# A change to a kernel

A Trainium2 kernel in raw Bass for eight cores. Each change is traced through the code before it is run; then its result is given, and at the end why.

## The inputs

From the reference program:

~~~python
D_MODEL = 1024
BATCH = 1
SEQ = 1024
DEPTH = 1
CHUNK = 64
D_MIX = D_MODEL
D_CONV = D_MIX // 2
CONV_WIDTH = 3
N_HEADS = 8
HEAD_DIM = (D_MIX - D_CONV) // N_HEADS
D_ATTN = N_HEADS * HEAD_DIM
ROT_DIM = HEAD_DIM // 4
ROPE_THETA = 500000.0
IDX_HEADS = 4
IDX_DIM = 64
IDX_ROT_DIM = IDX_DIM // 4
INDEX_TOPK = 256
Q_BLOCK = 128
EPS = 1e-6
SPLIT_SIZES = (
    D_CONV, D_CONV, D_CONV, D_CONV,
    D_ATTN, D_ATTN, D_ATTN, D_ATTN,
    IDX_HEADS * IDX_DIM, IDX_DIM, IDX_HEADS,
)
PROJ_DIM = sum(SPLIT_SIZES)
kernel_name = "hybrid_shortconv_dsa_sandwich"
_drawn_inputs = setup_inputs
def setup_inputs(seed: int = 0) -> dict:
    key = jax.random.key(seed)
    ks = jax.random.split(key, 7)
    x = jax.random.normal(ks[0], (BATCH, SEQ, D_MODEL), jnp.float32)
    norm_pre_g = 1.0 + 0.05 * jax.random.normal(ks[1], (DEPTH, D_MODEL), jnp.float32)
    w_in = jax.random.normal(ks[2], (DEPTH, D_MODEL, PROJ_DIM), jnp.float32) * (D_MODEL ** -0.5)
    conv_w = jax.random.normal(ks[3], (DEPTH, CONV_WIDTH, D_CONV), jnp.float32) * (CONV_WIDTH ** -0.5)
    w_out = jax.random.normal(ks[4], (DEPTH, D_MIX, D_MODEL), jnp.float32) * (D_MIX ** -0.5)
    norm_post_g = 1.0 + 0.05 * jax.random.normal(ks[5], (DEPTH, D_MODEL), jnp.float32)
    return {"x": x, "norm_pre_g": norm_pre_g, "w_in": w_in, "conv_w": conv_w,
            "w_out": w_out, "norm_post_g": norm_post_g}
def setup_inputs(seed=0):
    import zlib
    import numpy as np
    out = dict(_drawn_inputs(seed))
    spreads = {}
    factors = {}
    for name, (base, spread) in spreads.items():
        noise = np.random.default_rng([zlib.crc32(name.encode()), seed]).standard_normal(out[name].shape)
        drawn = base * np.exp(spread * noise) if base else spread * noise
        out[name] = __import__('jax').numpy.asarray(drawn.astype(out[name].dtype))
    for name, factor in factors.items():
        out[name] = (out[name] * factor).astype(out[name].dtype)
    return out
~~~

## The kernel

This version passes the check below. Parts that the changes do not touch are left out, as marked.

~~~python
from contextlib import ExitStack
import numpy as np
import concourse.bass as bass
from concourse import mybir
F32 = mybir.dt.float32
F32R = mybir.dt.float32r
BF16 = mybir.dt.bfloat16
F16 = mybir.dt.float16
I32 = mybir.dt.int32
I16 = mybir.dt.int16
U16 = mybir.dt.uint16
ALU = mybir.AluOpType
ACT = mybir.ActivationFunctionType
CORES = 8
BLOCK_OF_CORE = (0, 3, 4, 7, 1, 2, 5, 6)
P = 128
SEQ, DM = 1024, 1024
TILES = SEQ // P
KB = DM // P
HALF = 512
CHUNK = 64
TOPK = 256
HEADS, HD = 8, 64
IH = 4
ROT = 16
RH = ROT // 2
DC = 512
CB = DC // P
TAPS = 3
HALO = TAPS - 1
OWN = P + HALO
IQC = IH * HD + IH
PAIRS = HEADS // 2
BIG = 3.0e38
REFUSE = -3.3895314e38
EPS = 1e-6
SCALE = HD ** -0.5
IDX_SCALE = (HD ** -0.5) * (IH ** -0.5)
BITS = 16
RANK0 = 2.0 * TOPK
OVER = 4.0 * SEQ
WARM_UP = 9
K_UNITS = (0, 1, 2, 6)
Q_BLOCK, H_BLOCK, C_BLOCK, ZA_BLOCK, ZC_BLOCK, B_BLOCK = range(6)
BLOCK_COL = {"q": 4 * DC, "h": 0, "c": 2 * DC, "zc": 3 * DC, "b": DC, "za": 7 * DC}
Q_UNITS = (3, 4, 5, 7)
V_UNITS = tuple(range(8, 12))
OWN_UNITS = {0: Q_UNITS, **{b: tuple(range(8 + 4 * b, 12 + 4 * b)) for b in range(1, 6)}}
OUT_UNITS = tuple(range(32, 40))
CONV_UNITS = OWN_UNITS[H_BLOCK] + OWN_UNITS[C_BLOCK]
PLAIN_UNITS = (OWN_UNITS[ZC_BLOCK][2], OWN_UNITS[ZC_BLOCK][3])
WHOLE_UNITS = CONV_UNITS + PLAIN_UNITS
RING = 5
PLACES = (0, 1, 2, 3, 4, 0, 1, 3, 2, 4, 0, 3)
FIRST_TAIL = CONV_UNITS[-1] + 1
CONV_PLACES = (1, 2, 4, 0)
TAIL_PLACES = (6, 3, 1, 2, 4, 0, 5)
FIRST = 2 * P
def parts(*widths):
    at = [sum(widths[:n]) for n in range(len(widths) + 1)]
    return [slice(a, b) for a, b in zip(at, at[1:])]
GAIN_A, X_A, KI_A, W_A = parts(KB, HALF, HD, FIRST)
X_B, KI_B, W_B = parts(HALF, 3 * HD, FIRST)
KI_PARTS = (slice(0, 1), slice(1, 4), slice(4, 8))
def steps(text):
    names = [(word.rstrip(".0123456789"), word) for word in text.split()]
    return [(name, *(int(n) for n in word[len(name):].split(".") if n)) for name, word in names]
SP_STEPS = steps("""w20 w14 w15 w16 w17 w18 w19 w21 w22 w23 w24 w25 w26 w27 w28 w29 w30 w31 w32 w33 w34 w35 w36 w37 xr w38 w39""")
PE_STEPS = steps("""W1.0 W1.1 W1.2 W1.3 W2.0 W2.1 W2.2 W2.3 S0 W3.0 W3.1 S1 T0 W3.2 W3.3 T1 O0 W4.0 W4.1 S2 T2 O1 W4.2 W4.3 T3 O2
W5.0 W5.1 S3 W5.2 T4 W5.3 O3 T5 Y O4 F0 F1 T6 O5 F2 T7 F3 O6 F4 O7 F5 G0 G1""")
ACT_STEPS = steps("""h21 h22 h23 h24 e0 e1 h25 t0 e2 ta e3 t1 g0 g1 o0 h28 t2 o1 e4 g2 h29 e5 tc t3 g3 o2 h30 h31 h32 h33 e6 g4 g5
t4 e7 o3 h34 t5 h35 o4 g6 h36 t6 h37 o5 g7 h38 t7 h39 o6 o7""")
DVE_STEPS = steps("""u m0 m1 m2 p0 m3 r0 r1 ga p1 o0 r2 m4 p2 r3 o1 m5 gz p3 r4 o2 r5 m6 m7 p4 gb o3 r6 yq p5 o4 p6 r7 o5 p7 o6 o7""")
POOL_UNITS = tuple(n for n in range(20, 40) if n not in PLAIN_UNITS)
CONV_AFTER = 25
TASKS = {3: ["P"], 7: ["R4", "R5"], 8: ["R6", "R7"], 10: ["B"], 17: ["Q", "V0"], 18: ["V1"], 19: ["V2"], 21: ["V3"],
         24: ["V4"], 27: ["V5"], 28: ["H20"], 30: ["V6"], 31: ["V7"]}
V_BANK = (2, 5, 6, 0, 1, 3, 4, 7)
IDX_BANKS = (2, 5, 6)
K_BANK = (3, 5, 0, 3)
CONV_BANK = {H_BLOCK: 0, C_BLOCK: 4}
LOGITS = [(h, n) for h in range(IH) for n in range(2)]
def build(nc, t_in, out):
    ctx = ExitStack()
    base = [(nc.sbuf_base + 63) // 64 * 64]
    size = {F32: 4, F32R: 4, BF16: 2, F16: 2, I32: 4}
    def place(name, shape, dt, at=None):
        n = (size[dt] * int(np.prod(shape[1:])) + 31) // 32 * 32
        off = base[0] if at is None else at
        if at is None:
            base[0] += n
        assert off + n <= nc.sbuf_usable_end, (name, off, n, nc.sbuf_usable_end)
        return nc.alloc_sbuf_tensor_at(name, shape, dt, offset=off), off, off + n
    def sem(name):
        return ctx.enter_context(nc.semaphore(name))
    with ctx:
        xh, X, _ = place("xh", [P, KB, SEQ], F32R)
        xl, o_xl, x_end = place("xl", [P, KB, SEQ], F32R)
        xraw, _, _ = place("xraw", [P, KB, SEQ], F32, o_xl)
        KH, o_KH, _ = place("KH", [P, PAIRS, SEQ], F32R)
        KL, o_KL, _ = place("KL", [P, PAIRS, SEQ], F32R)
        rotG, _, _ = place("rotG", [P, SEQ], F32, o_KH + (PAIRS - 1) * 4 * SEQ)
        rotX, _, _ = place("rotX", [P, SEQ], F32, o_KH + (PAIRS - 2) * 4 * SEQ)
        Kf, _, _ = place("Kf", [P, PAIRS, SEQ], F32, o_KL)
        rows = [place(f"rows{t}", [P, DM], F32, (o_KH if t < 4 else o_KL) + 4 * DM * (t % 4))[0] for t in range(TILES)]
        VP, o_V, _ = place("VP", [P, TILES, HEADS, 2, HD], F32R)
        wlo, o_wlo, _ = place("wlo", [P, RING, 2 * HALF], F32R)
        wraw, _, _ = place("wraw", [P, RING, 2 * HALF], F32, o_wlo)
        whi, o_whi, _ = place("whi", [P, RING, 2 * HALF], F32R)
        whi_raw, _, _ = place("whi_raw", [P, RING, 2 * HALF], F32, o_whi)
        ident, _, _ = place("ident", [P, P], F32)
        ones, _, _ = place("ones", [P, P], F32)
        rbc, o_rbc, _ = place("rbc", [P, SEQ], F32)
        bias, _, o_high = place("bias", [P, SEQ], BF16, o_rbc)
        mE, _, _ = place("mE", [P, SEQ], BF16, o_rbc)
        mC, _, _ = place("mC", [P, SEQ], F16, o_high)
        junk_low, _, _ = place("junk_low", [P, SEQ], BF16, o_high)
        xo, o_xo, _ = place("xo", [P, 2, KB, P], F32R)
        xoh, xol = xo[:, 0, :, :], xo[:, 1, :, :]
        xg, _, _ = place("xg", [P, KB, OWN], F32)
        rotC, o_rot, _ = place("rotC", [P, SEQ], F32)
        rotS, _, _ = place("rotS", [P, SEQ], F32)
        QTh, _, _ = place("QTh", [P, PAIRS, P], F32R)
        QTl, _, _ = place("QTl", [P, PAIRS, P], F32R)
        key, o_key, _ = place("key", [P, SEQ], F32)
        kd, o_kd, _ = place("kd", [P, SEQ], F32)
        junk_high, _, _ = place("junk_high", [P, SEQ], BF16, o_kd)
        first_a, _, e = place("first_a", [P, W_A.stop], F32, o_key)
        first_b, _, e = place("first_b", [P, W_B.stop], F32, e)
        assert e <= o_kd + 4 * SEQ
        gain = first_a[:, GAIN_A]
        kt, _, _ = place("kt", [P, SEQ], I32, o_kd)
        adm2, _, _ = place("adm2", [P, SEQ], F32, o_kd)
        more = ((o_key, o_kd), (o_rot, o_rot + 4 * SEQ))
        more_raw = [place(f"more_raw{a}", [P, 2 * HALF], F32, o)[0] for a, (o, _) in enumerate(more)]
        more_lo = [place(f"more_lo{a}", [P, 2 * HALF], F32R, o)[0] for a, (o, _) in enumerate(more)]
        more_hi = [place(f"more_hi{a}", [P, 2 * HALF], F32R, o)[0] for a, (_, o) in enumerate(more)]
        def small(name, n):
            return place(name, [P, n], F32)[0]
        gp = small("gp", KB)
        taps, _, _ = place("taps", [P, CB, TAPS], F32)
        r2_diag, r2b = small("r2_diag", OWN), small("r2b", OWN)
        cosq, sinq = small("cosq", RH), small("sinq", RH)
        stdT, rstd = small("stdT", TILES), small("rstd", TILES)
        ssT = small("ssT", TILES)
        own = rstd[:, TILES - 1:TILES]
        half_rstd, half_rstd2, halo_rstd2 = small("half_rstd", 1), small("half_rstd2", 1), small("halo_rstd2", 1)
        eps, zero = small("eps", 1), small("zero", 1)
        wI = small("wI", IH)
        cnt, below, ge, cm, cand = (small(n, 1) for n in ("cnt", "below", "ge", "cm", "cand"))
        need, minus = small("need", 1), small("minus", 1)
        nmax, rsum, rinv = small("nmax", HEADS), small("rsum", HEADS), small("rinv", HEADS)
        sso, stdo, rstdo = small("sso", 4), small("stdo", 1), small("rstdo", 1)
        r1, r2 = small("r1", HEADS * RH), small("r2", HEADS * RH)
        wi2, _, e = place("wi2", [P, KB, P], F32R, o_V)
        kiraw, _, e = place("kiraw", [P, 4, HD], F32, e)
        iqh, o_iqh, e = place("iqh", [P, KB, IQC], F32R, e)
        iql, o_iql, e = place("iql", [P, KB, IQC], F32R, e)
        iqraw, _, _ = place("iqraw", [P, KB, IQC], F32, o_iql)
        kk, o_kk, e = place("kk", [P, SEQ], F32, e)
        assert e <= o_V + (TILES - 1) * 2 * 4 * DC
        kc, _, _ = place("kc", [P, SEQ], F32, o_kd)
        kiH, _, e = place("kiH", [P, SEQ], F32R, o_V)
        adm, _, e = place("adm", [P, SEQ], F32, e)
        qiH, _, e = place("qiH", [P, IH, P], F32R, e)
        qiL, o_qiL, e = place("qiL", [P, IH, P], F32R, e)
        iq, _, e = place("iq", [P, (IH + 1) * HD], F32, e)
        last_v = o_V + (TILES - 1) * 2 * 4 * DC
        assert e <= o_kk
        ks, _, _ = place("ks", [P, SEQ], F32, last_v)
        qs, _, _ = place("qs", [P, DC], F32, last_v)
        Pr, o_Pr, e = place("Pr", [P, 3, SEQ], F32, X)
        PT, o_PT, e = place("PT", [P, 2, TILES, 2, P], F32R, e)
        hT, _, e = place("hT", [P, CB, OWN], F32, e)
        u, _, e = place("u", [P, CB, OWN], F32, e)
        cv, _, e = place("cv", [P, CB, P], F32, e)
        cv1, _, e = place("cv1", [P, CB, P], F32, e)
        cv2, _, e = place("cv2", [P, CB, P], F32, e)
        tz, _, e = place("tz", [P, DC], F32, e)
        gz, _, e = place("gz", [P, DC], F32, e)
        ga, _, e = place("ga", [P, DC], F32, e)
        yf, _, e = place("yf", [P, PAIRS, P], F32, e)
        other, _, e = place("other", [P, 3, P], F32, e)
        yTh, _, e = place("yTh", [P, KB, P], F32R, e)
        yTl, _, e = place("yTl", [P, KB, P], F32R, e)
        assert e <= x_end
        over, _, _ = place("over", [P, SEQ], F32, o_Pr + 4 * SEQ)
# ... lines 188 to 191 left out
        banks = ctx.enter_context(nc.psum_tensor("banks", [P, 8, HALF], F32))
        pb = [banks[:, b, :] for b in range(8)]
        names = """gp_loaded ki_tables_loaded rope_loaded tables_loaded xg_loaded xo_loaded adm_loaded adm2_loaded taps_loaded xr_loaded gP_loaded
            wi_first ki_swapped stored consts_ready ident_ready x_hi x_lo wi_hi wi_lo iqw_hi iqw_lo
            w_hi w_lo v_w_hi xg_ready row_squares first_hi first_lo std_ready rstd_ready
# ... lines 197 to 201 left out
        S = {n: sem(n) for n in names}
# ... lines 203 to 210 left out
        def v_parts(t):
            return VP[:, t, :, 0, :], VP[:, t, :, 1, :]
        def s_bank(a):
            return 2 if a == 1 else 5 * (a % 2)
        def v_psum(t):
            return pb[V_BANK[t]].rearrange("p (a d) -> p a d", d=HD)
        def k_bank(b, n):
            return pb[K_BANK[b] + n]
        def ki_part(a):
            raw = (first_a[:, KI_A], first_b[:, KI_B])[a].rearrange("p (k d) -> p k d", d=HD) if a < 2 else kiraw[:]
            return raw, wi2[:, KI_PARTS[a], 0:HD], wi2[:, KI_PARTS[a], HD:P]
        def first_w(a):
            raw = (first_a[:, W_A], first_b[:, W_B])[a]
            return raw, whi[:, 0, a * FIRST:(a + 1) * FIRST], wlo[:, 0, a * FIRST:(a + 1) * FIRST]
        x_first = first_a[:, X_A], first_b[:, X_B]
        rest = slice(2 * FIRST, 2 * HALF)
        def junk_of(step):
            return junk_high if step < BITS else junk_low
        block = ctx.enter_context(nc.Block())
        def released(n):
            if n in K_UNITS:
                half, second = divmod(K_UNITS.index(n), 2)
                return (S["k_psum"], 4 * half + 4) if second else (S["k_half"], half + 1)
            if n in V_UNITS:
                return (S["v_unit"], n - V_UNITS[0] + 1) if n < V_UNITS[-1] else (S["v_psum"], TILES)
            if n in OUT_UNITS:
                return S["out_unit"], n - OUT_UNITS[0] + 1
            b, j = next((b, us.index(n)) for b, us in OWN_UNITS.items() if n in us)
            return (S["own_unit"], 3 * b + j + 1) if j < 3 else (S["own_psum"], b + 1)
        def place_of(n):
            if n in CONV_UNITS:
                return CONV_PLACES[CONV_UNITS.index(n) // 2]
            return PLACES[n] if n < len(PLACES) else TAIL_PLACES[(n - FIRST_TAIL) % len(TAIL_PLACES)]
        def in_hi_half(n):
            return n in CONV_UNITS and CONV_UNITS.index(n) % 2 == 1
        def unit_raw(n):
            a = place_of(n)
            if in_hi_half(n):
                return whi_raw[:, a, :]
            return wraw[:, a, :] if a < RING else more_raw[a - RING][:]
        def unit_lo(n):
            a = place_of(n)
            return wlo[:, a, :] if a < RING else more_lo[a - RING][:]
        def unit_hi(n):
            a = place_of(n)
            return whi[:, a, :] if a < RING else more_hi[a - RING][:]
        def unit_is_hi(n):
            if n in V_UNITS:
                return S["v_w_hi"], n - V_UNITS[0] + 1
            return S["w_hi"], sum(1 for m in range(n + 1) if m not in WHOLE_UNITS + V_UNITS)
        def unit_is_split(n):
            return S["w_lo"], sum(1 for m in range(n + 1) if m not in WHOLE_UNITS)
        def unit_arrived(n):
            if in_hi_half(n):
                return second_loaded[place_of(n)], 16
            return unit_loaded[place_of(n)], 16 * sum(1 for m in range(n + 1) if place_of(m) == place_of(n) and not in_hi_half(m))
# ... lines 267 to 281 left out
        def _(sp):
            def load_unit(n):
                if place_of(n) >= RING and n < FIRST_TAIL + len(TAIL_PLACES):
                    sp.wait_ge(*((S["bias_ready"], 1) if place_of(n) == RING else (S["k_rope"], 3)))
                elif n >= RING:
                    before = CONV_UNITS[0] if n in CONV_UNITS else n
                    sp.wait_ge(*released(max(m for m in range(before) if place_of(m) == place_of(n))))
                sp.dma_start(unit_raw(n), t_in["units"][n]).then_inc(unit_arrived(n)[0], 16)
            def load_x(k):
                sp.dma_start(xraw[:, k, :], t_in["xT"][k]).then_inc(x_loaded[k], 16)
            with nc.allow_non_contiguous_dma(reason="small tables"):
                def load_rows(t):
                    sp.dma_start(rows[t][:], t_in["x_rows"][t * P:(t + 1) * P, :]).then_inc(row_loaded[t], 16)
# ... lines 295 to 325 left out
                def gather_k(b):
                    sp.wait_ge(S["k_raw"], 2 * b + 2)
                    for r in range(2):
                        to, of = 2 * ROT * b + ROT * r, HD * r
                        sp.dma_start(rotG[to:to + ROT, :], Kf[of:of + ROT, b, :]).then_inc(S["k_gathered"], 16)
                        sp.dma_start(rotX[to:to + RH, :], Kf[of + RH:of + ROT, b, :]).then_inc(S["k_gathered"], 16)
                        sp.dma_start(rotX[to + RH:to + ROT, :], Kf[of:of + RH, b, :]).then_inc(S["k_gathered"], 16)
                def scatter_k(b):
                    sp.wait_ge(S["k_rope"], 3)
                    for r in range(2):
                        of, to = 2 * ROT * b + ROT * r, HD * r
                        sp.dma_start(Kf[to:to + ROT, b, :], rotG[of:of + ROT, :]).then_inc(k_back[b], 16)
                gather_k(0)
                gather_k(1)
                load_unit(8)
                load_unit(7)
                load_unit(9)
                load_unit(10)
                for a, table in enumerate((rotC, rotS)):
                    sp.dma_start(table[ROT:P, :], t_in["rot"][a][ROT:P, :]).then_inc(S["tables_loaded"], 16)
                load_unit(11)
                sp.dma_start(xg[:], t_in["own_T"]).then_inc(S["xg_loaded"], 16)
                sp.dma_start(taps[:], t_in["taps"]).then_inc(S["taps_loaded"], 16)
                sp.wait_ge(S["x_lo"], KB + 2)
                for a, x in enumerate((xh, xl)):
                    sp.dma_start(xo[:, a, :, :].bitcast(F32), x[:, :, SEQ - P:SEQ].bitcast(F32)).then_inc(S["xo_loaded"], 16)
                gather_k(2)
                gather_k(3)
                load_unit(12)
                load_unit(13)
                for b in range(PAIRS):
                    scatter_k(b)
                sp.wait_ge(S["search_step"], 2)
                sp.dma_start(adm2[:], t_in["admit"]).then_inc(S["adm2_loaded"], 16)
                for kind, *at in SP_STEPS:
                    if kind == "w":
                        load_unit(at[0])
                    if kind == "xr":
                        sp.wait_ge(S["own_psum"], 6)
                        sp.dma_start(xr[:], t_in["x_rows"][SEQ - P:SEQ, :]).then_inc(S["xr_loaded"], 16)
                        sp.dma_start(gP[:], t_in["post_gains"].to_broadcast((P, DM))).then_inc(S["gP_loaded"], 16)
                sp.wait_ge(S["out_ready"], 1)
                sp.dma_start(out[:, 0:HALF], oS[:, 0:HALF]).then_inc(S["stored"], 16)
                sp.wait_ge(S["stored"], 32)
        @block.gpsimd
        def _(pool):
            g = nc.gpsimd
            g.memset(ident[:], 0.0).then_inc(S["ident_ready"], 1)
            g.memset(ones[:], 1.0)
            g.memset(eps[:], EPS)
            g.memset(zero[:], 0.0).then_inc(S["consts_ready"], 1)
            pool.wait_ge(S["ident_ready"], 1)
            g.affine_select(out=ident[:], in_=ident[:], compare_op=ALU.not_equal, fill=1.0, base=0,
                            pattern=[[-1, P]], channel_multiplier=1).then_inc(S["ident_ready"], 1)
            def split_unit(n):
                pool.wait_ge(*unit_is_hi(n))
                g.tensor_tensor(unit_lo(n), unit_raw(n), unit_hi(n).bitcast(F32), ALU.subtract).then_inc(S["w_lo"], 1)
            pool.wait_ge(*unit_is_hi(0))
            g.tensor_tensor(wlo[:, 0, rest], wraw[:, 0, rest], whi[:, 0, rest].bitcast(F32), ALU.subtract).then_inc(S["w_lo"], 1)
            split_unit(1)
            def rotate_k():
                pool.wait_ge(S["ki_tables_loaded"], 32)
                pool.wait_ge(S["tables_loaded"], 32)
                pool.wait_ge(S["k_gathered"], 16 * 6 * PAIRS)
                g.tensor_tensor(rotX[:], rotX[:], rotS[:], ALU.mult).then_inc(S["k_rope"], 1)
                g.tensor_tensor(rotG[:], rotG[:], rotC[:], ALU.mult).then_inc(S["k_rope"], 1)
                pool.wait_ge(S["k_rope"], 2)
                g.tensor_tensor(rotG[:], rotG[:], rotX[:], ALU.add).then_inc(S["k_rope"], 1)
            def split_k(b):
                if b == 0:
                    for back in k_back:
                        pool.wait_ge(back, 32)
                g.tensor_scalar(KH[:, b, :], Kf[:, b, :], 1.0, None, ALU.mult).then_inc(S["k_hi"], 1)
                pool.wait_ge(S["k_hi"], b + 1)
                g.tensor_tensor(KL[:, b, :], Kf[:, b, :], KH[:, b, :].bitcast(F32), ALU.subtract).then_inc(S["k_lo"], 1)
            n = K_UNITS[2]
            pool.wait_ge(S["k2_hi"], 1)
            g.tensor_tensor(unit_lo(n)[:, 0:HALF], unit_raw(n)[:, 0:HALF], unit_hi(n)[:, 0:HALF].bitcast(F32), ALU.subtract).then_inc(S["k2_lo"], 1)
            pool.wait_ge(*unit_is_hi(n))
            g.tensor_tensor(unit_lo(n)[:, HALF:], unit_raw(n)[:, HALF:], unit_hi(n)[:, HALF:].bitcast(F32), ALU.subtract).then_inc(S["w_lo"], 1)
            pool.wait_ge(S["ki_rope"], 3)
            for n in range(2):
                cols = slice(n * HALF, (n + 1) * HALF)
                g.tensor_scalar(kiH[0:HD, cols], kk[0:HD, cols], 1.0, None, ALU.mult).then_inc(S["ki_hi"], 1)
            pool.wait_ge(S["ki_lo"], 2)
            for n in range(3, 10):
                split_unit(n)
            for n in (10, 11):
                pool.wait_ge(*unit_arrived(n))
                g.tensor_scalar(unit_hi(n), unit_raw(n), 1.0, None, ALU.mult).then_inc(S["v_w_hi"], 1)
                split_unit(n)
            pool.wait_ge(S["rope_loaded"], 32)
            pool.wait_ge(S["iq_rope"], 6)
            pool.wait_ge(S["q_ready"], 1)
            rotate(pool, g, qs[:], HEADS, S["q_rope"])
            pool.wait_ge(S["xg_loaded"], 16)
            pool.wait_ge(S["gp_loaded"], 16)
            g.tensor_tensor(xg[:], xg[:], gp[:].unsqueeze(2).to_broadcast((P, KB, OWN)), ALU.mult).then_inc(S["xg_ready"], 1)
            rotate_k()
            for b in range(PAIRS):
                split_k(b)
            def convolve():
                done = S["conv_step"]
                pool.wait_ge(S["taps_loaded"], 16)
                pool.wait_ge(S["u_ready"], 1)
                for tap, to in ((2, cv), (1, cv1), (0, cv2)):
                    g.tensor_tensor(to[:], u[:, :, tap:tap + P], taps[:, :, tap:tap + 1].to_broadcast((P, CB, P)), ALU.mult).then_inc(done, 1)
                pool.wait_ge(done, 2)
                g.tensor_tensor(cv[:], cv[:], cv1[:], ALU.add).then_inc(done, 1)
                pool.wait_ge(done, 4)
                g.tensor_tensor(cv[:], cv[:], cv2[:], ALU.add).then_inc(done, 1)
            for n in POOL_UNITS:
                if n == POOL_UNITS[1]:
                    pool.wait_ge(S["bias_ready"], 1)
                split_unit(n)
                if n == CONV_AFTER:
                    convolve()
        @block.tensor
        def _(pe):
            mm = nc.tensor.matmul
            def three(acc, lh, ll, rh, rl_, first, last):
                mm(acc, lh, rh, start=first, stop=False)
                mm(acc, lh, rl_, start=False, stop=False)
                return mm(acc, ll, rh, start=False, stop=last)
            def k_job(cb, n, k, unit, kk_):
                wh = unit_hi(unit).rearrange("p (k c) -> p k c", k=4)[:, kk_, (cb % 2) * P:(cb % 2 + 1) * P]
                wl = unit_lo(unit).rearrange("p (k c) -> p k c", k=4)[:, kk_, (cb % 2) * P:(cb % 2 + 1) * P]
                cols = slice(n * HALF, (n + 1) * HALF)
                return three(k_bank(cb, n), wh, wl, xh[:, k, cols], xl[:, k, cols], k == 0, k == KB - 1)
            pe.wait_ge(S["ident_ready"], 2)
            for _ in range(WARM_UP):
                mm(pb[7][:, 0:P], ident[:], ident[:], start=True, stop=True)
            pe.wait_ge(S["wi_lo"], 1)
            for n in range(2):
                cols = slice(n * HALF, (n + 1) * HALF)
                w_hi = [whi[:, 0, cb * P:(cb + 1) * P] for cb in range(2)]
                w_lo = [wlo[:, 0, cb * P:(cb + 1) * P] for cb in range(2)]
                pe.wait_ge(S["x_hi"], n + 1)
                mm(pb[n], wi2[:, 0, :], xh[:, 0, cols], start=True, stop=False)
                pe.wait_ge(S["first_hi"], 1)
                for cb in range(2):
                    mm(k_bank(cb, n), w_hi[cb], xh[:, 0, cols], start=True, stop=False)
                pe.wait_ge(S["x_lo"], n + 1)
                mm(pb[n], wi2[:, 0, :], xl[:, 0, cols], start=False, stop=False)
                for cb in range(2):
                    mm(k_bank(cb, n), w_hi[cb], xl[:, 0, cols], start=False, stop=False)
                pe.wait_ge(S["first_lo"], 1)
                for cb in range(2):
                    mm(k_bank(cb, n), w_lo[cb], xh[:, 0, cols], start=False, stop=False)
            for k in range(1, KB):
                if k in (1, 4):
                    pe.wait_ge(S["wi_lo"], 2 if k == 1 else 3)
                for n in range(2):
                    pe.wait_ge(S["x_lo"], 2 * k + n + 1 if k < 2 else k + 3)
                    cols = slice(n * HALF, (n + 1) * HALF)
                    mm(pb[n], wi2[:, k, :], xh[:, k, cols], start=False, stop=False)
                    i = mm(pb[n], wi2[:, k, :], xl[:, k, cols], start=False, stop=(k == KB - 1))
                    if k == KB - 1:
                        i.then_inc(S["ki_psum"], 1)
                if k == 1:
                    pe.wait_ge(S["first_lo"], 2)
                if k in (2, 4):
                    pe.wait_ge(*unit_is_split(k // 4))
                for cb in range(2):
                    for n in range(2):
                        i = k_job(cb, n, k, k // 4, k % 4)
                        if k == KB - 1:
                            i.then_inc(S["k_psum"], 1)
                        elif k == 3 and cb == n == 1:
                            i.then_inc(S["k_half"], 1)
            own_cols = slice(SEQ - P, SEQ)
            for k in range(KB):
                if k % 4 == 0:
                    pe.wait_ge(S["iqw_lo"], k // 4 + 1)
                acc = pb[2][:, 0:IQC]
                i = three(acc, xh[:, k, own_cols], xl[:, k, own_cols], iqh[:, k, :], iql[:, k, :], k == 0, k == KB - 1)
            i.then_inc(S["iq_psum"], 1)
            def own_unit(b, j, bank):
                n = OWN_UNITS[b][j]
                pe.wait_ge(*unit_is_split(n))
                hi, lo = unit_hi(n), unit_lo(n)
                for kk_ in range(2):
                    k = 2 * j + kk_
                    cols = slice(kk_ * HALF, (kk_ + 1) * HALF)
                    x_hi, x_lo = (xh[:, k, own_cols], xl[:, k, own_cols]) if b == Q_BLOCK else (xoh[:, k, :], xol[:, k, :])
                    i = three(pb[bank], x_hi, x_lo, hi[:, cols], lo[:, cols], k == 0, k == KB - 1)
                i.then_inc(S["own_unit"] if j < 3 else S["own_psum"], 1)
            def plain_unit(b, j, bank):
                n = OWN_UNITS[b][j]
                pe.wait_ge(*unit_arrived(n))
                for kk_ in range(2):
                    k = 2 * j + kk_
                    i = mm(pb[bank], xg[:, k, HALO:OWN], unit_raw(n)[:, kk_ * HALF:(kk_ + 1) * HALF], start=(k == 0), stop=(k == KB - 1))
                i.then_inc(S["own_unit"] if j < 3 else S["own_psum"], 1)
            def conv_unit(b, j):
                n = OWN_UNITS[b][j]
                pe.wait_ge(*unit_arrived(n))
                for k in (2 * j, 2 * j + 1):
                    for cb in range(CB):
                        cols = slice((k % 2) * HALF + cb * P, (k % 2) * HALF + (cb + 1) * P)
                        i = mm(pb[CONV_BANK[b] + cb][:, 0:OWN], unit_raw(n)[:, cols], xg[:, k, :], start=(k == 0), stop=(k == KB - 1))
                i.then_inc(S["own_unit"] if j < 3 else S["own_psum"], 1)
            def k_second(k, cb):
                unit = K_UNITS[2 + k // 4]
                if k == 0:
                    pe.wait_ge(S["k2_lo"], 1)
                if k in (2, 4):
                    pe.wait_ge(*unit_is_split(unit))
                for n in range(2):
                    if k == 0:
                        pe.wait_ge(S["ki_sum"] if cb == 2 else S["k_raw"], n + 1)
                    i = k_job(cb, n, k, unit, k % 4)
                    if k == KB - 1:
                        i.then_inc(S["k_psum"], 1)
                    elif k == 3 and cb == 3 and n == 1:
                        i.then_inc(S["k_half"], 1)
            def norm_rows():
                pe.wait_ge(S["consts_ready"], 1)
                pe.wait_ge(S["rstd_ready"], 1)
                for n, b in enumerate((7, 2)):
                    if b == 2:
                        pe.wait_ge(S["iq_ready"], 1)
                    for t in range(4):
                        i = nc.tensor.transpose(pb[b][:, t * P:(t + 1) * P], rstd[:, 4 * n + t:4 * n + t + 1].to_broadcast((P, P)), ident[:])
                    i.then_inc(S["rbc_psum"], 1)
            def logits(j):
                h, n = LOGITS[j]
                if j >= 3:
                    pe.wait_ge(S["key_step"], j - 2)
                cols = slice(n * HALF, (n + 1) * HALF)
                mm(pb[IDX_BANKS[j % 3]], qiH[:, h, :], kiH[:, cols], start=True, stop=False)
                mm(pb[IDX_BANKS[j % 3]], qiL[:, h, :], kiH[:, cols], start=False, stop=True).then_inc(S["logit_psum"], 1)
# ... lines 558 to 627 left out
            for kind, *at in PE_STEPS:
                a = at[0] if at else None
                if kind == "W":
# ... lines 631 to 634 left out
                    if a == C_BLOCK and j == 0:
                        pe.wait_ge(S["v_lo"], TILES)
                    if a == ZA_BLOCK and j == 0:
                        pe.wait_ge(S["u_ready"], 1)
                        pe.wait_ge(S["xo_loaded"], 32)
                    if a == ZC_BLOCK and j == 0:
                        pe.wait_ge(S["gated"], 1)
                    if a == B_BLOCK and j == 0:
# ... lines 643 to 645 left out
                    else:
                        (plain_unit if OWN_UNITS[a][j] in PLAIN_UNITS else own_unit)(a, j, 7)
                if kind == "S":
                    if a == 0:
# ... lines 650 to 716 left out
        def _(act):
            A = nc.scalar.activation
            def round_unit(n):
                act.wait_ge(*unit_arrived(n))
                if n == K_UNITS[2]:
                    A(unit_hi(n)[:, 0:HALF], unit_raw(n)[:, 0:HALF], ACT.Copy).then_inc(S["k2_hi"], 1)
                    A(unit_hi(n)[:, HALF:], unit_raw(n)[:, HALF:], ACT.Copy).then_inc(S["w_hi"], 1)
                    return
                A(unit_hi(n), unit_raw(n), ACT.Copy).then_inc(S["v_w_hi"] if n in V_UNITS else S["w_hi"], 1)
            nc.scalar.preload_act_table(ACT.Sqrt)
            def round_ki(a):
                raw, hi, _ = ki_part(a)
                A(hi, raw, ACT.Copy).then_inc(S["wi_hi"], 1)
            def round_first(a):
                raw, hi, _ = first_w(a)
                A(hi, raw, ACT.Copy).then_inc(S["first_hi"], 1)
            def round_x(k, raw, cols):
                A(xh[:, k, cols], raw, ACT.Copy, scale=gain[:, k:k + 1]).then_inc(S["x_hi"], 1)
            def square_rows(t):
                act.wait_ge(row_loaded[t], 16)
                A(rows[t][:], rows[t][:], ACT.Square, accum_out=ssT[:, t:t + 1]).then_inc(S["row_squares"], 1)
            half = [slice(n * HALF, (n + 1) * HALF) for n in range(2)]
            act.wait_ge(first_loaded[0], 16)
            round_x(0, x_first[0], half[0])
            round_first(0)
            act.wait_ge(first_loaded[1], 16)
            round_x(0, x_first[1], half[1])
            round_ki(1)
            round_first(1)
            act.wait_ge(x_loaded[1], 16)
            for n in range(2):
                round_x(1, xraw[:, 1, half[n]], half[n])
            act.wait_ge(*unit_arrived(0))
            A(whi[:, 0, rest], wraw[:, 0, rest], ACT.Copy).then_inc(S["w_hi"], 1)
            for k in range(2, KB):
                act.wait_ge(x_loaded[k], 16)
                round_x(k, xraw[:, k, :], slice(0, SEQ))
                if k == 3:
                    act.wait_ge(ki_w_loaded, 16)
                    round_ki(2)
                    round_unit(1)
            for t in range(4):
                square_rows(t)
            for a in range(2):
                act.wait_ge(iq_w_loaded[a], 16)
                A(iqh[:, 4 * a:4 * a + 4, :], iqraw[:, 4 * a:4 * a + 4, :], ACT.Copy).then_inc(S["iqw_hi"], 1)
            round_unit(2)
            for n in range(2):
                act.wait_ge(S["ki_psum"], n + 1)
                A(ks[0:HD, half[n]], pb[n][HD:P, :], ACT.Copy).then_inc(S["ki_tmp"], 1)
            square_rows(4)
            for t in range(5, TILES):
                square_rows(t)
            act.wait_ge(S["consts_ready"], 1)
            act.wait_ge(S["row_squares"], TILES)
            A(stdT[:], ssT[:], ACT.Sqrt, bias=eps[:], scale=1.0 / DM).then_inc(S["std_ready"], 1)
            act.wait_ge(S["iq_psum"], 1)
            act.wait_ge(S["rstd_ready"], 1)
            A(iq[:, 0:IH * HD], pb[2][:, 0:IH * HD], ACT.Copy, scale=own)
            A(wI[:], pb[2][:, IH * HD:IQC], ACT.Copy, scale=own).then_inc(S["iq_ready"], 1)
            for n, b in enumerate((7, 2)):
                act.wait_ge(S["rbc_psum"], n + 1)
                A(rbc[:, half[n]], pb[b], ACT.Copy).then_inc(S["rbc_ready"], 1)
            round_unit(3)
            act.wait_ge(S["qiT_psum"], 1)
            A(qiH[0:HD, :, :].rearrange("p h s -> p (h s)"), pb[2][0:HD, :], ACT.Copy).then_inc(S["qi_hi"], 1)
            act.wait_ge(S["qi_hi"], 1)
            A(qiH[HD:P, :, :], qiH[0:HD, :, :].bitcast(F32), ACT.Copy).then_inc(S["qi_hi"], 1)
            nc.scalar.preload_act_table(ACT.Exp)
            for j, (h, n) in enumerate(LOGITS):
                act.wait_ge(S["logit_psum"], j + 1)
                A(pb[IDX_BANKS[j % 3]], pb[IDX_BANKS[j % 3]], ACT.Relu, scale=IDX_SCALE).then_inc(S["relu_ready"], 1)
                if j == 2:
                    round_unit(4)
                if j == 5:
                    round_unit(5)
                    round_unit(6)
            for n in (7, 8, 9):
                round_unit(n)
            def task(s):
                if s[0] == "H":
                    round_unit(int(s[1:]))
                if s == "P":
                    act.wait_ge(S["own_psum"], 1)
                    A(qs[:], pb[7], ACT.Copy, scale=own).then_inc(S["q_ready"], 1)
                if s == "B":
                    act.wait_ge(S["r2_psum"], 1)
                    A(r2b[:], pb[7][:, 0:OWN], ACT.Copy).then_inc(S["r2_ready"], 1)
                if s[0] == "Q":
                    act.wait_ge(S["qT_psum"], 1)
                    A(QTh[:].rearrange("p b s -> p (b s)"), pb[7], ACT.Copy).then_inc(S["qT_hi"], 1)
                if s[0] == "V":
                    t = int(s[1:])
                    act.wait_ge(S["v_psum"], t + 1)
                    A(v_parts(t)[0], v_psum(t), ACT.Copy, scale=rstd[:, t:t + 1]).then_inc(S["v_hi"], 1)
            def count(step, src):
                act.wait_ge(S["cand_ready"], step + 1 + (step >= BITS))
                A(junk_of(step)[:, HALF:SEQ], src, ACT.Sign, scale=-1.0, bias=cand[:], accum_out=below[:]).then_inc(S["below_ready"], 1)
            act.wait_ge(S["key_step"], 14)
            for step in range(2 * BITS + 1):
                for s in TASKS.get(step, ()):
                    task(s)
                if step == BITS:
                    act.wait_ge(S["search_step"], 1)
                    A(kd[:], key[:].bitcast(I16)[:, 1::2], ACT.Identity, bias=need[:], scale=65536.0).then_inc(S["kd_ready"], 1)
                if step < 2 * BITS:
                    low = step >= BITS
                    count(step, key[:, HALF:SEQ] if low else key[:, HALF:SEQ].bitcast(I16)[:, 1::2])
                if step == 2 * BITS - 1:
                    act.wait_ge(S["cand_ready"], 2 * BITS + 2)
                    act.wait_ge(S["below_ready"], 2 * BITS)
                    act.wait_ge(S["sel_step"], 3 * 2 * BITS)
                    A(junk_low[:], key[:], ACT.Sign, scale=-1.0, bias=cand[:], accum_out=below[:]).then_inc(S["below_ready"], 1)
                    A(minus[:], cand[:], ACT.Copy, scale=-OVER).then_inc(S["over_step"], 1)
                    act.wait_ge(S["over_step"], 1)
                    act.wait_ge(S["v_psum"], TILES)
                    A(over[:], key[:], ACT.Identity, bias=minus[:], scale=OVER).then_inc(S["over_ready"], 1)
            for kind, *at in ACT_STEPS:
                a = at[0] if at else None
                if kind == "v":
                    task(f"V{a}")
                if kind == "h":
                    round_unit(a)
                if kind == "ta":
                    act.wait_ge(S["own_psum"], ZA_BLOCK + 1)
                    A(tz[:], pb[7], ACT.Tanh, scale=half_rstd[:]).then_inc(S["tz_ready"], 1)
                if kind == "tc":
                    act.wait_ge(S["own_psum"], ZC_BLOCK + 1)
                    act.wait_ge(S["gated"], 1)
                    A(tz[:], pb[7], ACT.Tanh, scale=half_rstd[:]).then_inc(S["tz_ready"], 1)
                if kind == "e":
                    act.wait_ge(S["s_masked"], a + 1)
                    A(Pr[:, a % 3, :], Pr[:, a % 3, :], ACT.Exp, bias=nmax[:, a:a + 1], scale=-1.0, accum_out=rsum[:, a:a + 1]).then_inc(S["p_ready"], 1)
                if kind == "t":
                    if a >= 2:
                        act.wait_ge(S["o_psum"], a - 1)
                    for hf in range(2):
                        act.wait_ge(S["t_psum"], 2 * a + hf + 1)
                        A(PT[:, a % 2, 4 * hf:4 * hf + 4, 0, :], pb[2 + hf].rearrange("p (j s) -> p j s", s=P), ACT.Copy).then_inc(S["t_hi"], 1)
                if kind == "o":
                    act.wait_ge(S["o_psum"], a + 1)
                    if a >= 2:
                        act.wait_ge(S["o_summed"], a - 1)
                    A(other[0:HD, a % 2, :], pb[4][HD:P, 0:P], ACT.Copy).then_inc(S["o_other"], 1)
                if kind == "g":
                    mine = slice(a * HD, (a + 1) * HD)
                    act.wait_ge(S["gated"], 1)
                    act.wait_ge(S["p_inv"], 2 * a + 2)
                    A(ga[:, mine], ga[:, mine], ACT.Copy, scale=rinv[:, a:a + 1]).then_inc(S["ga_scaled"], 1)
            nc.scalar.preload_act_table(ACT.Sqrt)
            act.wait_ge(S["t_lo"], 2 * HEADS)
            act.wait_ge(S["ya_lo"], PAIRS)
            for n in range(2):
                act.wait_ge(S["out_psum"], n + 1)
                A(sqo[:, n * HALF:(n + 1) * HALF], pb[n], ACT.Square, accum_out=sso[:, n:n + 1]).then_inc(S["out_sq"], 1)
            act.wait_ge(S["out_step"], 1)
            act.wait_ge(S["out_sq"], 2)
            A(stdo[:], sso[:, 1:2], ACT.Sqrt, bias=sso[:, 2:3], scale=1.0 / DM).then_inc(S["out_std"], 1)
            act.wait_ge(S["out_ready"], 2)
            nc.scalar.dma_start(out[:, HALF:DM], oS[:, HALF:DM]).then_inc(S["stored"], 16)
        @block.vector
        def _(dve):
            V = nc.vector
            def rest_of_ki(a):
                raw, hi, lo = ki_part(a)
                V.tensor_tensor(lo, raw, hi.bitcast(F32), ALU.subtract).then_inc(S["wi_lo"], 1)
            def rest_of_first(a):
                raw, hi, lo = first_w(a)
                dve.wait_ge(S["first_hi"], a + 1)
                V.tensor_tensor(lo, raw, hi.bitcast(F32), ALU.subtract).then_inc(S["first_lo"], 1)
            def rest_of_x(k, raw, cols):
                V.scalar_tensor_tensor(xl[:, k, cols], raw, gain[:, k:k + 1], xh[:, k, cols].bitcast(F32), ALU.mult, ALU.subtract).then_inc(S["x_lo"], 1)
            half = [slice(n * HALF, (n + 1) * HALF) for n in range(2)]
            dve.wait_ge(first_loaded[0], 16)
            V.tensor_scalar(ki_part(0)[1], ki_part(0)[0], 1.0, None, ALU.mult).then_inc(S["wi_first"], 1)
            dve.wait_ge(S["wi_first"], 1)
            rest_of_ki(0)
            dve.wait_ge(S["x_hi"], 1)
            rest_of_x(0, x_first[0], half[0])
            rest_of_first(0)
            dve.wait_ge(S["x_hi"], 2)
            rest_of_x(0, x_first[1], half[1])
            dve.wait_ge(S["wi_hi"], 1)
            rest_of_ki(1)
            rest_of_first(1)
            for k in range(1, KB):
                for n, cols in enumerate(half if k == 1 else (slice(0, SEQ),)):
                    dve.wait_ge(S["x_hi"], 3 + n if k == 1 else k + 3)
                    rest_of_x(k, xraw[:, k, cols], cols)
                if k == 3:
                    dve.wait_ge(S["wi_hi"], 2)
                    rest_of_ki(2)
            for a in range(2):
                dve.wait_ge(S["iqw_hi"], a + 1)
                V.tensor_tensor(iql[:, 4 * a:4 * a + 4, :], iqraw[:, 4 * a:4 * a + 4, :], iqh[:, 4 * a:4 * a + 4, :].bitcast(F32), ALU.subtract).then_inc(S["iqw_lo"], 1)
            def scale_k(j):
                b, n = divmod(j, 2)
                cols = slice(n * HALF, (n + 1) * HALF)
                dve.wait_ge(S["k_psum"], j + 1)
                dve.wait_ge(S["rbc_ready"], n + 1)
                V.tensor_tensor(Kf[:, b, cols], k_bank(b, n), rbc[:, cols], ALU.mult).then_inc(S["k_raw"], 1)
            def scale_h():
                dve.wait_ge(S["own_psum"], H_BLOCK + 1)
                dve.wait_ge(S["r2_ready"], 1)
                V.tensor_tensor(hT[:], banks[:, 0:CB, 0:OWN], r2b[:].unsqueeze(1).to_broadcast((P, CB, OWN)), ALU.mult).then_inc(S["h_ready"], 1)
            def rest_of_v(t):
                hi, lo = v_parts(t)
                dve.wait_ge(S["v_hi"], t + 1)
                V.scalar_tensor_tensor(lo, v_psum(t), rstd[:, t:t + 1], hi.bitcast(F32), ALU.mult, ALU.subtract).then_inc(S["v_lo"], 1)
            for n in range(2):
                dve.wait_ge(S["ki_tmp"], n + 1)
                V.tensor_tensor(kk[0:HD, half[n]], pb[n][0:HD, :], ks[0:HD, half[n]], ALU.add).then_inc(S["ki_sum"], 1)
            dve.wait_ge(S["ki_tables_loaded"], 32)
            dve.wait_ge(S["ki_sum"], 2)
            V.tensor_tensor(kc[0:ROT, :], kk[0:ROT, :], rotC[0:ROT, :], ALU.mult).then_inc(S["ki_rope"], 1)
            dve.wait_ge(S["std_ready"], 1)
            V.reciprocal(rstd[:], stdT[:]).then_inc(S["rstd_ready"], 1)
            dve.wait_ge(S["ki_swapped"], 32)
            V.tensor_tensor(ks[0:ROT, :], ks[0:ROT, :], rotS[0:ROT, :], ALU.mult).then_inc(S["ki_rope"], 1)
            dve.wait_ge(S["ki_rope"], 2)
            V.tensor_tensor(kk[0:ROT, :], kc[0:ROT, :], ks[0:ROT, :], ALU.add).then_inc(S["ki_rope"], 1)
            dve.wait_ge(S["rope_loaded"], 32)
            dve.wait_ge(S["iq_ready"], 1)
            V.memset(iq[:, IH * HD:(IH + 1) * HD], 0.0)
            rotate(dve, V, iq[:, 0:IH * HD], IH, S["iq_rope"])
            for j in range(2):
                scale_k(j)
# ... lines 944 to 959 left out
            KEY_STEP = S["key_step"]
            def add_head(j):
                h, n = LOGITS[j]
                dst, logit = key[:, half[n]], pb[IDX_BANKS[j % 3]]
                dve.wait_ge(S["relu_ready"], j + 1)
                if h == 0:
                    V.scalar_tensor_tensor(dst, logit, wI[:, 0:1], adm[:, half[n]], ALU.mult, ALU.add).then_inc(KEY_STEP, 1)
                else:
                    dve.wait_ge(KEY_STEP, j - 1)
                    V.scalar_tensor_tensor(logit if h == IH - 1 else dst, logit, wI[:, h:h + 1], dst, ALU.mult, ALU.add).then_inc(KEY_STEP, 1)
            def norm_key(n):
                V.tensor_tensor(key_psum[n], key_psum[n], rbc[:, half[n]], ALU.mult).then_inc(KEY_STEP, 1)
            def key_mask(n):
                V.tensor_scalar(kt[:, half[n]], key_psum[n].bitcast(I32), 31, 0x7fffffff, ALU.arith_shift_right, ALU.bitwise_and).then_inc(KEY_STEP, 1)
            def flip_key(n):
                V.tensor_tensor(key[:, half[n]].bitcast(I32), key_psum[n].bitcast(I32), kt[:, half[n]], ALU.bitwise_xor).then_inc(KEY_STEP, 1)
# ... lines 976 to 993 left out
            def task(s):
                if s[0] == "R":
                    scale_k(int(s[1:]))
                if s[0] == "V":
                    rest_of_v(int(s[1:]))
                if s[0] == "Q":
                    dve.wait_ge(S["qT_hi"], 1)
                    V.tensor_tensor(QTl[:].rearrange("p b s -> p (b s)"), pb[7], QTh[:].bitcast(F32).rearrange("p b s -> p (b s)"), ALU.subtract).then_inc(S["qT_lo"], 1)
            SM = S["search_step"]
# ... lines 1003 to 1105 left out
                    def y_high(h):
                        V.tensor_tensor(yTh[:, part[h], :], gate[h], cv[:, part[h], :], ALU.mult).then_inc(S["yc_hi"], 1)
                    def y_whole(h):
                        V.tensor_tensor(gate[h], gate[h], cv[:, part[h], :], ALU.mult).then_inc(S["y_conv"], 1)
                    def y_low(h):
                        dve.wait_ge(S["yc_hi"], h + 1)
                        dve.wait_ge(S["y_conv"], h + 1)
                        V.tensor_tensor(yTl[:, part[h], :], gate[h], yTh[:, part[h], :].bitcast(F32), ALU.subtract).then_inc(S["yc_lo"], 1)
# ... lines 1114 to 1134 left out
def kernel(x, norm_pre_g, w_in, conv_w, w_out, norm_post_g):
# ... lines 1136 to 1169 left out
        def own_last(a):
            return np.concatenate([np.zeros(a.shape[:-1] + (behind,), np.float32), a[..., 0:r.stop]], axis=-1)
# ... lines 1172 to 1183 left out
    aps = {n: nc.dram_tensor(n, a.shape, mybir.dt.from_np(a.dtype), kind="ExternalInput").ap() for n, a in maps[0].items()}
    out = nc.dram_tensor("out", (P, DM), F32, kind="ExternalOutput").ap()
# ... lines 1186 to 1189 left out
~~~

## The check

Each version is built for the chip and then run in the instruction-level simulator with its race detector on. The run must end, and the outputs must be finite and agree with the reference within bounds. A version can fail by a data race, a semaphore race, a deadlock, NaN or inf, wrong values, a read of memory that it has not written, or a refusal by the build. The simulator fills memory that was never written with NaN and refuses most reads of bytes that still belong to an earlier tile.

## Change 1, to the kernel above

~~~diff
--- before.py
+++ after.py
@@ -48,7 +48,7 @@
 OWN_UNITS = {0: Q_UNITS, **{b: tuple(range(8 + 4 * b, 12 + 4 * b)) for b in range(1, 6)}}
 OUT_UNITS = tuple(range(32, 40))
 CONV_UNITS = OWN_UNITS[H_BLOCK] + OWN_UNITS[C_BLOCK]
-PLAIN_UNITS = (OWN_UNITS[ZC_BLOCK][2], OWN_UNITS[ZC_BLOCK][3])
+PLAIN_UNITS = OWN_UNITS[ZA_BLOCK]
 WHOLE_UNITS = CONV_UNITS + PLAIN_UNITS
 RING = 5
 PLACES = (0, 1, 2, 3, 4, 0, 1, 3, 2, 4, 0, 3)
@@ -68,13 +68,13 @@
 SP_STEPS = steps("""w20 w14 w15 w16 w17 w18 w19 w21 w22 w23 w24 w25 w26 w27 w28 w29 w30 w31 w32 w33 w34 w35 w36 w37 xr w38 w39""")
 PE_STEPS = steps("""W1.0 W1.1 W1.2 W1.3 W2.0 W2.1 W2.2 W2.3 S0 W3.0 W3.1 S1 T0 W3.2 W3.3 T1 O0 W4.0 W4.1 S2 T2 O1 W4.2 W4.3 T3 O2
 W5.0 W5.1 S3 W5.2 T4 W5.3 O3 T5 Y O4 F0 F1 T6 O5 F2 T7 F3 O6 F4 O7 F5 G0 G1""")
-ACT_STEPS = steps("""h21 h22 h23 h24 e0 e1 h25 t0 e2 ta e3 t1 g0 g1 o0 h28 t2 o1 e4 g2 h29 e5 tc t3 g3 o2 h30 h31 h32 h33 e6 g4 g5
+ACT_STEPS = steps("""h24 e0 e1 h25 t0 e2 ta e3 t1 g0 g1 o0 h26 h27 h28 t2 o1 e4 g2 h29 e5 tc t3 g3 o2 h30 h31 h32 h33 e6 g4 g5
 t4 e7 o3 h34 t5 h35 o4 g6 h36 t6 h37 o5 g7 h38 t7 h39 o6 o7""")
 DVE_STEPS = steps("""u m0 m1 m2 p0 m3 r0 r1 ga p1 o0 r2 m4 p2 r3 o1 m5 gz p3 r4 o2 r5 m6 m7 p4 gb o3 r6 yq p5 o4 p6 r7 o5 p7 o6 o7""")
 POOL_UNITS = tuple(n for n in range(20, 40) if n not in PLAIN_UNITS)
 CONV_AFTER = 25
 TASKS = {3: ["P"], 7: ["R4", "R5"], 8: ["R6", "R7"], 10: ["B"], 17: ["Q", "V0"], 18: ["V1"], 19: ["V2"], 21: ["V3"],
-         24: ["V4"], 27: ["V5"], 28: ["H20"], 30: ["V6"], 31: ["V7"]}
+         24: ["V4"], 27: ["V5"], 30: ["V6"], 31: ["V7"]}
 V_BANK = (2, 5, 6, 0, 1, 3, 4, 7)
 IDX_BANKS = (2, 5, 6)
 K_BANK = (3, 5, 0, 3)
@@ -435,7 +435,7 @@
                 pool.wait_ge(done, 4)
                 g.tensor_tensor(cv[:], cv[:], cv2[:], ALU.add).then_inc(done, 1)
             for n in POOL_UNITS:
-                if n == POOL_UNITS[1]:
+                if n == POOL_UNITS[0]:
                     pool.wait_ge(S["bias_ready"], 1)
                 split_unit(n)
                 if n == CONV_AFTER:
@@ -830,6 +830,7 @@
                     A(minus[:], cand[:], ACT.Copy, scale=-OVER).then_inc(S["over_step"], 1)
                     act.wait_ge(S["over_step"], 1)
                     act.wait_ge(S["v_psum"], TILES)
+                    act.wait_ge(S["xo_loaded"], 32)
                     A(over[:], key[:], ACT.Identity, bias=minus[:], scale=OVER).then_inc(S["over_ready"], 1)
             for kind, *at in ACT_STEPS:
                 a = at[0] if at else None
~~~

### Trace

1. Hunks in order.
 - `PLAIN_UNITS` goes from (26, 27) to `OWN_UNITS[ZA_BLOCK]` = (20, 21, 22, 23). `WHOLE_UNITS` becomes 12..23.
 - `ACT_STEPS` loses h21, h22, h23 and gains h26, h27 between o0 and h28.
 - `TASKS` loses H20 at step 28.
 - The Pool `bias_ready` wait moves from `POOL_UNITS[1]` (21) to `POOL_UNITS[0]` (24).
 - ACT gains `wait_ge(S["xo_loaded"], 32)` before it writes `over`.

2. Do the `w_hi` counts match? `unit_is_hi` skips WHOLE and V units. Units 0..7 give 1..8, then 24 gives 9, 25 gives 10, 26 gives 11, 27 gives 12 and 39 gives 24. ACT issues h24, h25, h26, h27, h28 ... h39, ascending, each once. They agree.

3. Do the `w_lo` counts match? Units 0..11 give 12, unit 24 gives 13 and 39 gives 28. Pool splits 0, 1, 2, 3..9, 10, 11, then `POOL_UNITS` = 24..39. The order is the same, and `CONV_AFTER` 25 is still in the tuple, so `convolve` is issued.

4. Places do not depend on PLAIN: 20→6, 21→3, 22→1, 23→2, 24→4, 25→0, 26→5, 27→6, 28→3. `unit_arrived(21)` counts 3, 7, 11, 21 = 64; for 22 it counts 1, 6, 12, 22 = 64; for 20 it is 16. The next load at place 3 (28) waits `released(21)` = own_unit 11, which PE increments after reading the raw. No later load can satisfy or spoil these waits.

5. Does `plain_unit` give the ZA product? `own_unit` uses columns `kk_*HALF` of hi and lo with x·gain. `plain_unit` uses the same columns of raw with `xg[:, k, HALO:OWN]`, where xg is own_T times gp. The passing kernel mixed both forms in one ZC sum, so their scales agree. Bank 7 and the increments are unchanged. The operands are F32 with F32, the same form as before.

6. Is xg ready at W3.0? Pool increments `xg_ready` after the multiply. PE's wait is not printed (kernel partly left out), but W1.0 already reads xg in `conv_unit`, earlier in PE order, and that code is untouched.

7. Which waits vanish from W3.x? `w_lo` for 20..23. Bank 7 was last used for V tile 7, and W2.0 waits `v_lo` TILES before W3.0 starts it again. The `u_ready` and `xo_loaded` waits stay at W3.0. Nothing is uncovered there.

8. Unit 26 now needs a hi copy: `more_hi[0]` sits at o_kd, over kd, kt and adm2. Can a DVE read still be pending? Its load waits `bias_ready`. h26 also stands after e0, which waits `s_masked` 1, a DVE result after the selection. VectorE is strict FIFO, so its earlier reads are behind that. ACT's own kd and junk writes are covered by the same `bias_ready` chain, not by being earlier on ACT. Load 33 waits `released(26)` = own_unit 15, after W4.2.

9. Unit 27 writes hi over rotS. Its load waits own_unit 10, and SP earlier waited `k_rope` 3 for unit 20. Pool's rotX product is done by then, and Pool had waited `ki_rope` 3 for DVE's reads. That place is free, and unit 20 never wrote rotS.

10. Is there a cycle through h26 and h27? ACT reaches them after o0, hence after PE's O0. Load 27 needs W3.0 and load 28 needs W3.1; both precede O0. PE's W4.2 needs split 26. Pool does 24, 25, `convolve`, 26; `convolve` needs `u_ready`, which PE had already met at W3.0. PE's W4.0 needs split 24, and h24 is ACT's first step; load 24 needs own_unit 8 from W2.1. No cycle.

11. Why the `xo_loaded` wait? `over` overlies xh block 1, whose last 128 columns the xo DMA reads. Removing H20 drops ACT's link with SP's later loads. The Trainium skill on DMA says only a full semaphore count shows that transfers have landed; 32 covers both copies. They are issued before SP's wait on `search_step` 2, after loads already served, so ACT cannot stall on them for ever.

12. Do the other writers over x keep that order? `u` reaches xh block 7's last columns, and cv1 spans 34880..36928 from X, covering xl block 0's own columns at 36352. Pool now waits `bias_ready` before 24, and `u_ready` before `convolve`. The link from `over_ready` to `bias_ready` is left out, but the selection logically uses `over`. Pool's earlier bias wait needs nothing that Pool does later, so it adds no cycle.

13. Weighing: every count, release and place agrees with the printed lines. The riskiest new access is h26's write over kd, closed by the load's `bias_ready` wait and e0's `s_masked`. Next is `over` against the xo copies, closed by the added wait. The residue is unseen code with fixed counts. The forecast is a pass.

Verdict before the run: it passes the check (chance of passing: 87 in 100).

### Result

The version passed the check. It also gave the right result on a Trainium2 chip.

## Why change 1 passed

A near version failed with a data race:

~~~text
RaceCondition: Single-core race (core 0)
WRITE(over_154) without proper synchronization with prior op READ(xh_49) that updates xo_loaded to 16, but this WRITE only waited on xo_loaded >= 0. The prior op is SDMA packets on HWDGE queue of SP (qSPDynamicHW) engines 0,1,2,3,4,5,6,7,8,9,10,11,12,13,14,15 (#56 on engine 0).
Prior Instruction I-230 :  SP DMACopy wait:S[x_lo]>=10 out=[dt.float32@xo_77_set:[[2048, 128], [128, 8], [1, 128]]] in=[dt.float32@xh_49_set+896:[[8192, 128], [1024, 8], [1, 128]]] queue=qSPDynamicHW mode=Copy oob_is_err=True cce_op=AluOpType.bypass single_packet=False ant_dge_precooked=False  update:S[xo_loaded]+=16
[cut]
~~~

From that version to this one:

~~~diff
--- before.py
+++ after.py
@@ -831,4 +831,5 @@
                     act.wait_ge(S["over_step"], 1)
                     act.wait_ge(S["v_psum"], TILES)
+                    act.wait_ge(S["xo_loaded"], 32)
                     A(over[:], key[:], ACT.Identity, bias=minus[:], scale=OVER).then_inc(S["over_ready"], 1)
             for kind, *at in ACT_STEPS:
~~~

The most fragile place is ACT's write of `over`. It is placed at `o_Pr + 4 * SEQ`, which is block 1 of `xh`. SP's first `xo` copy reads columns 896 to 1023 of every block of `xh`.

The near version's message names exactly that pair: WRITE(over_154) against READ(xh_49) by I-230, "only waited on xo_loaded >= 0". That version differs only by the missing `act.wait_ge(S["xo_loaded"], 32)`. The first copy brings the semaphore to 16 and the second, of `xl`, to 32, so the added wait covers both.

The kernel before the change had no such wait. There `28: ["H20"]` likely protected the write. `round_unit(20)` waited for the arrival of unit 20, which SP issued after the `xo` copies, and only later did ACT write `over`. By the DMA skill page, a semaphore increment lands only after the same SDMA engine's earlier writes; the message shows the copy on all 16 engines. The change drops H20, and units 7 to 9, which ACT still awaits before `over`, are issued before the copies.

The deciding rule comes from message and code: the writer must be ordered after the DMA's completion. That H20 carried this order is an inference, since no run isolates it.

The trace in hindsight. The forecast was right. Step 11 decided it: it found the overlap in block 1, the link lost with H20, and the wait of 32 for two copies. Step 7 is false in "Bank 7 was last used for V tile 7": `CONV_BANK` puts C_BLOCK at 4, and `4 + cb` reaches bank 7 in W2.0 to W2.3. The line before W3.0 that most likely covers it is the `u_ready` wait, not `v_lo`; the body of DVE's `u` step, which would show the reads of banks 4 to 7, is left out. Steps 6, 8, 10 and 12 lean on left-out lines: the `xg_ready` wait, `s_masked`, the S, T and O bodies, and the route from `over_ready` to `bias_ready`. The pass settles these doubts for the simulator. Step 13 ranked `h26` above `over`, yet the near run shows the race at `over`.

To carry over. When a wait on a late-issued DMA is removed or moved on an engine, list that engine's next writes over bytes that earlier DMAs on that queue read, and check that each is still ordered after those DMAs' completion.
